# A change to a kernel

A Trainium2 kernel in raw Bass. Each change is traced through the code before it is run; then its result is given, and at the end why.

## The inputs

From the reference program:

~~~python
D_MODEL = 1024
BATCH = 1
SEQ = 256
DEPTH = 2
CHUNK = 64
Q_BLOCK = 128
HEAD_DIM = 64
D_MIX = D_MODEL
A_HEADS = 6
A_LEFT_CHUNKS = 8
A_REL_MAX = 128
A_NUM_REL = CHUNK + A_REL_MAX
B_HEADS = 5
IDX_HEADS = 8
IDX_DIM = 32
TOPK_MAX = 256
C_HEADS = 5
C_Q_RANK = 384
C_KV_RANK = 256
C_NOPE = 64
C_ROPE = 32
C_V = 64
D_FF = 2816
ROPE_THETA = 10000.0
EPS = 1e-6
NEG = -1e30
A_W = A_HEADS * HEAD_DIM
B_W = B_HEADS * HEAD_DIM
C_W = C_HEADS * C_V
IN_SIZES = (A_W, A_W, A_W, B_W, B_W, B_W, IDX_HEADS * IDX_DIM, IDX_DIM, IDX_HEADS,
            C_Q_RANK, C_KV_RANK, C_ROPE)
D_IN = 3 * A_W + 3 * B_W + IDX_HEADS * IDX_DIM + IDX_DIM + IDX_HEADS + C_Q_RANK + C_KV_RANK + C_ROPE
DEPTH_2 = 1
CTX_LEN = 256
GRID_W = 64
ML_WIDTH = D_MODEL // 2
ML_HEADS = 4
ML_HEAD_DIM = ML_WIDTH // ML_HEADS
ML_CHUNK = 128
GLA_WIDTH = D_MODEL - ML_WIDTH
GLA_HEADS = 4
GLA_DV = GLA_WIDTH // GLA_HEADS
GLA_KEY_WIDTH = GLA_WIDTH // 2
GLA_DK = GLA_KEY_WIDTH // GLA_HEADS
GLA_RANK = 16
def setup_inputs(seed=0):
    out = dict(first_inputs(seed))
    for name, value in second_inputs(seed + 1).items():
        if name != "x":
            out[name + "_2"] = value
    return out
def setup_inputs(seed=0):
    import zlib
    import numpy as np
    out = dict(_drawn_inputs(seed))
    spreads = {}
    factors = {'a_rel_bias': 3.405,
     'c_q_norm': 8.0,
     'c_kv_norm': 6.835,
     'ffn2_norm': 3.423,
     'b_mod_2': 2.813,
     'norm1_g_2': 7.836,
     'ml_norm_g_2': 64.0,
     'gla_alpha_b_2': 7.131,
     'gla_norm_g_2': 21.65,
     'norm2_g_2': 52.08,
     'norm_f_g_2': 8.463,
     'ml_conv_w_2': 6.406}
    for name, (base, spread) in spreads.items():
        noise = np.random.default_rng([zlib.crc32(name.encode()), seed]).standard_normal(out[name].shape)
        drawn = base * np.exp(spread * noise) if base else spread * noise
        out[name] = jnp.asarray(drawn.astype(out[name].dtype))
    for name, factor in factors.items():
        out[name] = (out[name] * factor).astype(out[name].dtype)
    return out
~~~

## The kernel

This version passes the check below. Parts that the changes do not touch are left out, as marked.

~~~python
import numpy as np
import concourse.bass as bass
from concourse import mybir
from contextlib import ExitStack
F32 = mybir.dt.float32
U32 = mybir.dt.uint32
F32R = mybir.dt.float32r
ALU = mybir.AluOpType
ACT = mybir.ActivationFunctionType
AX = mybir.AxisListType
NEG = -1e30
LOW = -3e38
EPS = 1e-6
# ... lines 14 to 18 left out
        self.sem, self.n, self.k = sem, 0, 0
    def up(self):
        self.n += 1
        return self.sem, 1
    def last(self):
        return self.sem, self.n
    def next(self):
        self.k += 1
        return self.sem, self.k
# ... lines 28 to 30 left out
    def up(self):
        self.n += 16
        return self.sem, 16
    def next(self):
        self.k += 16
        return self.sem, self.k
# ... lines 37 to 53 left out
        self.stage, self.freed, self.after = stage, freed, after
def build(nc, A, out):
    ctx = ExitStack()
    with ctx:
# ... lines 58 to 64 left out
        PB = [BANK_PAIRS[i // 2][:, i % 2 * 512:(i % 2 + 1) * 512] for i in range(8)]
        NS, SLOT, BIGN = 5, 2240, 18468
        with (nc.sbuf_tensor("RAW", [128, NS * SLOT], F32) as RAW, nc.sbuf_tensor("HTF", [128, 8192], F32) as HTF,
              nc.sbuf_tensor("BIG", [128, BIGN], F32) as BIG, nc.sbuf_tensor("HIF", [128, NS * SLOT], F32) as HIF):
# ... lines 69 to 80 left out
        MODC = sb("MODC", 128, 64)
        SM = sb("SM", 128, 256)
        ONES = sb("ONES", 128, 128)
# ... lines 84 to 86 left out
        v_step, s_step = sig("v_step"), sig("s_step")
# ... lines 88 to 92 left out
        MEM = [(RAW, HIGH, LOWS, i * SLOT, i * SLOT) for i in range(NS)] + \
# ... lines 94 to 96 left out
        first_high, first_low = sig("first_high"), sig("first_low")
# ... lines 98 to 102 left out
        out_done, bank_full, query_done = sig("out_done"), sig("bank_full"), sig("query_done")
        TILES, tenant = [], [None] * NX
        def plan(src, shape, freed, after, split=True, stage=None, slots=NS):
# ... lines 106 to 111 left out
            raw, high, low, a, c = MEM[i]
# ... lines 113 to 179 left out
        SECOND = plan_second()
# ... lines 181 to 196 left out
        made = {"high": 0, "low": 0}
        def highs(e, t):
            highs_upto(e, FAR_HIGH[t.n])
        def highs_upto(e, n):
            while made["high"] < n:
                u = TILES[made["high"]]
                made["high"] += 1
                if u.split:
                    e.wait_ge(slot_in[u.slot].sem, 16 * u.visit)
                    e.activation(u.h, u.raw, ACT.Copy).then_inc(*high_done.up())
        def lows(e, t):
            lows_upto(e, FAR_LOW[t.n])
        def lows_upto(e, n):
            while made["low"] < n:
                u = TILES[made["low"]]
                made["low"] += 1
# ... lines 213 to 215 left out
        def high_piece(e, t, x):
            q = slice(4 * x, 4 * x + 4)
            made["high"] = t.n + 1
# ... lines 219 to 222 left out
            e.activation(t.h[:, q, :], t.raw[:, q, :], ACT.Copy).then_inc(*(high_done if x else first_high).up())
        def low_piece(e, t, x):
            q = slice(4 * x, 4 * x + 4)
            made["low"] = t.n + 1
# ... lines 227 to 230 left out
            e.tensor_tensor(t.l[:, q, :], t.raw[:, q, :], t.h[:, q, :].bitcast(F32),
                            ALU.subtract).then_inc(*(low_done if x else first_low).up())
        def tile_ready(e, t):
# ... lines 234 to 240 stand in the diff
            e.tensor_tensor(t.l[:, q, :], t.raw[:, q, :], t.h[:, q, :].bitcast(F32),
                            ALU.subtract).then_inc(*(low_done if x else first_low).up())
        def mm3(e, o, ls, rs, first=0, end=None):
# ... lines 244 to 278 left out
        def setup_tensor(e):
            e.wait_ge(ones_done.sem, 1)
            for _ in range(8):
                e.matmul(PB[4][:, 0:128], ONES[:, :], ONES[:, :], start=True, stop=True)
            e.wait_ge(ident_in.sem, 16)
        def setup_vector(e):
            e.memset(ONES[:, :], 1.0).then_inc(*ones_done.up())
# ... lines 286 to 289 left out
        sq_done, ms_done, rs_done = sig("sq_done"), sig("ms_done"), sig("rs_done")
        hn_v, hn_s = sig("hn_v"), sig("hn_s")
        sqrt_tried = sig("sqrt_tried")
        turned, ht_high, ht_low, ht_shift = sig("turned"), sig("ht_high"), sig("ht_low"), sig("ht_shift")
# ... lines 294 to 302 stand in the diff
        def squares_pieces(e, pieces, hn):
            for b, lo, hi, arrived in pieces:
                e.wait_ge(*arrived)
                e.activation(hn[:, b, lo:hi], X[:, b, lo:hi], ACT.Square, scale=1.0 / 32,
                             accum_out=SQ[:, 2 * b + (lo > 0):2 * b + (lo > 0) + 1]).then_inc(*sq_done.up())
        def sqrt_scalar(e, dst):
            e.wait_ge(*ms_done.next())
            e.activation(dst, dst, ACT.Sqrt).then_inc(*rs_done.up())
        counted = {"sq": 0}
        def rstd_vector(e, pieces):
# ... lines 313 to 315 left out
            e.scalar_tensor_tensor(RSTD, parts[:, 0, :], EPS, parts[:, 1, :], ALU.add, ALU.add).then_inc(*v_step.up())
            e.wait_ge(*v_step.last())
            e.reciprocal(RSTD, RSTD).then_inc(*ms_done.up())
        def rstd_of(e, views, n, dst, junk):
            for i, v in enumerate(views):
                x = e.tensor_tensor_reduce(out=junk[:, i * n:(i + 1) * n], in0=v, in1=v, scale=1.0, scalar=0.0,
                                           op0=ALU.mult, op1=ALU.add, accum_out=dst[:, i:i + 1])
            x.then_inc(*v_step.up())
            e.wait_ge(*v_step.last())
            e.tensor_scalar(dst, dst, 1.0 / n, EPS, ALU.mult, ALU.add).then_inc(*v_step.up())
            e.wait_ge(*v_step.last())
            e.reciprocal(dst, dst).then_inc(*ms_done.up())
        def normed_vector(e, pieces, hn):
            rstd_vector(e, pieces)
            e.wait_ge(*rs_done.next())
# ... lines 331 to 333 left out
        def normed_scalar(e, pieces, ready, x_before, hn, halves=0):
# ... lines 335 to 337 left out
            e.wait_ge(*rs_done.last())
            for j in range(4):
                q = slice(j * 256, (j + 1) * 256)
                e.activation(hn[:, 0, q], X[:, 0, q], ACT.Copy, scale=RSTD[:, 0:1]).then_inc(*hn_s.up())
# ... lines 342 to 368 left out
        def turn_scalar(e, gain, banks, arriving=None):
            turn_count["s"] += 1
            for kc in range(8):
                e.wait_ge(turned.sem, 8 * (turn_count["s"] - 1) + kc + 1)
                hd, _, ps = turned_views(kc, banks)
                e.activation(hd, ps, ACT.Copy, scale=1.0 if gain is None else gain(kc)).then_inc(*ht_high.up())
# ... lines 375 to 398 left out
        def turn_shifted_scalar(e, name):
            turn_count["s"] += 1
            for kc in range(8):
                e.wait_ge(*ht_shift.next())
                e.activation(HTH[:, kc, 0:256], HTF[:, 4096 + kc * 512:4096 + kc * 512 + 256],
                             ACT.Copy).then_inc(*ht_high.up())
# ... lines 405 to 450 left out
        def first_down(e, x):
# ... lines 452 to 456 left out
            e.tensor_tensor(t.l[:, x, :], t.raw[:, x, :], t.h[:, x, :].bitcast(F32),
                            ALU.subtract).then_inc(*(low_done if x else first_low).up())
# ... lines 459 to 467 left out
        def ffn_tensor(e, i):
            base = 22 * i
            context = i == 3
# ... lines 471 to 479 left out
            def down(f):
                w, c = FFN[i]["down"][f // 2], f % 3
                if (i, f) == (0, 0):
                    e.wait_ge(first_low.sem, 3)
# ... lines 484 to 497 left out
            for f in range(22):
# ... lines 499 to 503 left out
                if f == 0 and i == 0:
# ... lines 505 to 507 left out
                    for x in range(2):
                        e.wait_ge(*(low_done if x else first_low).at(1))
# ... lines 510 to 515 left out
                    e.wait_ge(first_low.sem, 2)
# ... lines 517 to 548 left out
        def ffn_vector(e, i):
# ... lines 550 to 552 left out
            context = i == 3
# ... lines 554 to 571 left out
            def modulation(t, n, w):
                if w == 0:
                    e.wait_ge(slot_in[t.slot].sem, 16 * t.visit)
                for h in range(2):
                    c, rows = 48 * w + 2 * n + h, t.raw[:, h, :]
                    x = e.tensor_tensor_reduce(out=F_HN[:, h, :] if n < 8 and w == 0 else rows, in0=rows, in1=CROW[w],
                                               scale=1.0, scalar=0.0, op0=ALU.mult, op1=ALU.add,
                                               accum_out=MODC[:, c:c + 1])
# ... lines 580 to 648 left out
        def ffn_scalar(e, i):
# ... lines 650 to 652 left out
            context = i == 3
# ... lines 654 to 697 left out
        bias_in, bias_masked = arrival("bias_in"), sig("bias_masked")
# ... lines 699 to 731 left out
        SHIFT, EXPSUM, RECIP = (SM[:, x:x + 2 * n].rearrange("p (a b) -> p a b", b=2)
# ... lines 733 to 760 left out
        PAIRS = []
# ... lines 762 to 1155 left out
        def hybrid_scalar(e, l):
# ... lines 1157 to 1162 left out
            for what, *a in ORDER:
                if what == "prod":
# ... lines 1165 to 1174 left out
                    e.activation(H[:, b, j * 280:(j + 1) * 280], prod_bank(n), ACT.Copy,
                                 scale=RSTD[:, b:b + 1]).then_inc(*win_read.up())
# ... lines 1177 to 1197 left out
                elif what == "score":
# ... lines 1199 to 1206 left out
                    for b in range(2):
                        x = e.activation(P_EXP[:, i % 2, PART[b]], score_bank(i)[:, PART[b]], ACT.Exp,
                                         scale=1.0 if PAIRS[i][2] is None else -1.0, bias=SHIFT[:, i % 2, b:b + 1], accum_out=EXPSUM[:, i % 4, b:b + 1])
# ... lines 1210 to 1251 left out
        bank_read_v, bank_read_s = sig("bank_read_v"), sig("bank_read_s")
# ... lines 1253 to 1256 left out
        MO = reg(2, 512)
# ... lines 1258 to 1262 left out
        AT_K = reg.at
        KTOK = reg(4, 512)
        VA = reg(4, 4, 129)
        GV, GR, GQ, GK = reg(4, 512), reg(2, 512), reg(2, 256), reg(2, 512)
# ... lines 1267 to 1293 left out
        HM = CTXF[:, 0:4, :]
        HMV = HM.rearrange("p (b q) n -> p b q n", q=2)
# ... lines 1296 to 1357 left out
        def read_of(name):
            _, engine, *_, nth, _ = USES[USE[name]]
            return (bank_read_v if engine == "V" else bank_read_s).at(nth)
# ... lines 1361 to 1394 left out
        HEADS_BEFORE, OT_BEFORE, MASKED_BEFORE = 28, 16, 2
        hm_done, mask_done = sig("hm_done"), sig("mask_done")
# ... lines 1397 to 1596 left out
        def mixer_vector(e):
# ... lines 1598 to 1703 left out
            def outputs_divided(n):
# ... lines 1705 to 1720 left out
                x.then_inc(*hm_done.up())
# ... lines 1722 to 1728 left out
            e.wait_ge(*read_of("VC0"))
            e.wait_ge(*read_of("VC1"))
            e.tensor_tensor(GT, GATES[:, :, 0:16], GB.unsqueeze(1).broadcast_to([128, 4, 16]), ALU.add).then_inc(*v_step.up())
# ... lines 1732 to 1787 left out
            for f in range(2):
                bv = BB[:, 1, f, :].rearrange("p (c t) -> p c t", t=64)
                lv = LA[:, 1, f, :].rearrange("p (c t) -> p c t", t=64)
                context = slice(256, 512)
# ... lines 1792 to 1806 left out
            e.wait_ge(*read_of("VD1"))
# ... lines 1808 to 1810 left out
            e.wait_ge(*read_of("GK0"))
# ... lines 1812 to 1865 left out
        def mixer_scalar(e):
# ... lines 1867 to 1871 left out
            def silu(dst, h):
                e.wait_ge(*conv_done.next())
                e.activation(dst[:, h, :], dst[:, h, :], ACT.Silu).then_inc(*conv_silu.up())
# ... lines 1875 to 1884 left out
            def own_keys(n):
                for p in range(2):
# ... lines 1887 to 1889 left out
                    e.activation(PS1[:, 2 * p:2 * p + 2, :].rearrange("p h t -> p (h t)"), PB[4 + p][:, 0:258],
                                 ACT.Copy).then_inc(*intra_read.up())
# ... lines 1892 to 1895 left out
            e.wait_ge(*read_of("LA11"))
            e.activation(BB, LA, ACT.Abs).then_inc(*s_step.up())
            e.wait_ge(*s_step.last())
            e.activation(BB, BB, ACT.Exp, scale=-1.0).then_inc(*s_step.up())
# ... lines 1900 to 1902 left out
            e.activation(LF_, LF_, ACT.Exp, scale=-1.0).then_inc(*s_step.up())
            e.wait_ge(*s_step.last())
            e.activation(BB, BB, ACT.Ln, bias=ONES[:, 0:1]).then_inc(*fn_out.up())
            e.activation(LF_, LF_, ACT.Ln, bias=ONES[0:8, 0:1]).then_inc(*fn_out.up())
# ... lines 1907 to 1924 left out
            def decay_powers(d):
# ... lines 1926 to 1931 left out
                e.activation(QQ[d], DIFF, ACT.Exp, scale=1.0 / 16).then_inc(*s_step.up())
                e.wait_ge(*s_step.last())
                e.activation(KK[d], DIFF, ACT.Exp, scale=-1.0 / 16)
                e.activation(QE[d], BB[:, d, :, 0:256], ACT.Exp, scale=1.0 / 16).then_inc(*gla_exp.up())
# ... lines 1936 to 1955 left out
            e.activation(IDENTR, IDENT, ACT.Copy)
            for d in range(2):
                for x in range(2):
                    y = e.activation(MASKR[d][:, x, :].rearrange("p (i t) -> p i t", i=2),
                                     MASK[:, d, :].unsqueeze(1).broadcast_to([128, 2, 128]), ACT.Copy)
# ... lines 1961 to 1972 left out
            own_keys(1)
            evacuate(e, "S", "GR10")
            own_keys(2)
# ... lines 1976 to 1981 stand in the diff
        copy_full, copy_s, copy_v = sig("copy_full"), sig("copy_s"), sig("copy_v")
        pair_full, pair_done = sig("pair_full"), sig("pair_done")
        add_full, carried, carry_read = sig("add_full"), sig("carried"), sig("carry_read")
        keep = Region(BIG, AT_A, AT_A + 3084 + 5120)
        KST = [keep(4, 256)]
        keep.at += 8
        KST.append(keep(4, 256))
        AT_PLACE = keep(4, 512)
        AT = [[shaped(AT_PLACE[:, 2 * d + b, :], (4, 128)) for b in range(2)] for d in range(2)]
        SS = [[keep(2, 128) for n in range(4)] for d in range(2)]
        CHUNKS = [[4, 5, 6, 7, 0, 1, 2, 3], [7, 6, 5, 4, 3, 2, 1, 0]]
        squares, oo_done, gated = sig("squares"), sig("oo_done"), sig("hg_done")
        MOD_ROWS = nc.dram_tensor("mod_rows", (2, 1024), F32, kind="Internal").ap()
        OO = BIG[:, AT_K + 2048:AT_K + 4096].rearrange("p (b n) -> p b n", b=2)
        R8 = SM[:, 224:240]
        TT = BIG[:, BIGN - 2048:BIGN - 1024]
        assert TT.shape[1] == 1024 and BIGN - 2048 == AT_K + 2048 + 2064 + 2048 + 1024
        def outputs_of(h, b):
            return PB[6 + h][:, b * 256:(b + 1) * 256]
# ... lines 2001 to 2004 left out
        def gla_tensor(e):
# ... lines 2006 to 2010 left out
            for d in (1, 0):
                if d == 0:
                    e.wait_ge(*read_of("GR10"))
                    e.wait_ge(*read_of("GR11"))
                    e.wait_ge(hm_done.sem, 4)
                for g in (1, 0):
# ... lines 2017 to 2019 left out
                    x.then_inc(*copy_full.up())
            def pairs(b):
                s = slice(b * 128, (b + 1) * 128)
                for d in range(2):
                    for f in range(2):
                        for h in range(2):
                            r = slice(64 * h, 64 * h + 64)
                            y = e.matmul(PB[4 + h][:, (2 * d + f) * 128:(2 * d + f + 1) * 128], KK[d][r, f, s], QQ[d][r, f, s],
                                         start=True, stop=True)
# ... lines 2029 to 2039 stand in the diff
                        for h in range(2):
                            k, v = f * 128 + 64 * h, f * 256 + 128 * h
                            y = e.matmul(PB[2 * d + 1][64 * h:64 * h + 64, f * 128:(f + 1) * 128], KST[d][:, b, k:k + 64],
                                         GV[:, b, v:v + 128], start=b == 2, stop=b == 3)
                y.then_inc(*add_full.up())
            def add(n):
                for f in range(2):
                    for d in range(2):
                        b, x = CHUNKS[d][n] // 2, CHUNKS[d][n] % 2
                        for h in range(2):
                            r, k, v = slice(64 * x, 64 * x + 64), f * 128 + 64 * h, f * 256 + 128 * h
                            y = e.matmul(state_bank(d, n)[64 * h:64 * h + 64, f * 128:(f + 1) * 128], KST[d][r, b, k:k + 64],
                                         GV[r, b, v:v + 128], start=True, stop=True)
                        if f == 1:
                            y.then_inc(*add_full.up())
            def carry(n):
                for d in range(2):
# ... lines 2057 to 2062 left out
                    for f in range(2):
                        for h in range(2):
                            r, c = slice(64 * h, 64 * h + 64), (2 * b + f) * 128
                            y = e.matmul(PB[6 + h][64 * x:64 * x + 64, c:c + 128], QE[d][r, f, ch * 64:(ch + 1) * 64],
                                         SS[d][n - 4][r, f, :], start=False,
# ... lines 2068 to 2096 stand in the diff
                    gm = GM[:, d, :].unsqueeze(1).broadcast_to([128, 2, 128])
                    av = [AT[d][b].rearrange("p (f x) t -> p f x t", x=2)[:, :, x, :] for x in range(2)]
                    for x in range(2):
                        pv = PB[4 + x][:, d * 256:(d + 1) * 256].rearrange("p (h t) -> p h t", h=2)
                        y = e.copy_predicated(av[x], gm.bitcast(U32), pv)
                y.then_inc(*pair_done.up())
            def update(n):
                for d in range(2):
# ... lines 2105 to 2108 left out
                    else:
                        e.wait_ge(carried.sem, 2 * (n - 4) + d + 1)
                    for f in range(2):
# ... lines 2112 to 2155 stand in the diff
            e.tensor_scalar(r, r, 1.0 / 128, EPS, ALU.mult, ALU.add).then_inc(*v_step.up())
            e.wait_ge(*v_step.last())
            e.reciprocal(r, r).then_inc(*ms_done.up())
        TURN_MIX = (4, 5, 1, 3)
        def mix_turn(e):
            e.wait_ge(*oo_done.next())
            for kc in range(4):
                if kc == 0:
                    e.wait_ge(pair_done.sem, 2)
                elif kc == 2:
                    e.wait_ge(carried.sem, 6)
                for b in range(2):
                    last = e.transpose(PB[TURN_MIX[kc]][:, b * 128:b * 128 + 128], OO[:, b, kc * 128:(kc + 1) * 128], IDENT)
                last.then_inc(*turned.up())
        def mix_turn_scalar(e):
            for kc in range(4):
                e.wait_ge(turned.sem, 8 * turn_count["s"] + kc + 1)
                hd, _, ps = turned_views(kc, TURN_MIX)
                e.activation(hd, ps, ACT.Copy, scale=mixed_gain(kc)).then_inc(*ht_high.up())
# ... lines 2175 to 2191 left out
        OG = [[OO[:, b, 512:1024].rearrange("p (f h n) -> p f h n", f=2, h=2)[:, :, h, :] for h in range(2)] for b in range(2)]
        GRG = [[GR[:, b, :].rearrange("p (f h n) -> p f h n", f=2, h=2)[:, :, h, :] for h in range(2)] for b in range(2)]
        def mix_out_vector(e):
            def gate(b):
                for h in (1, 0):
                    if h == 0:
                        e.wait_ge(squares.sem, 2 + 2 * b)
# ... lines 2199 to 2230 stand in the diff
            lower(1)
            for j in range(1, 4):
                mix_update(e, 0, j)
            first_norm_vector(e)
# ... lines 2235 to 2245 stand in the diff
                    if 4 * b + k > 1:
                        e.wait_ge(ot_low.sem, OT_BEFORE + 4 * b + k - 1)
                    e.activation(HTH[:, 4 + k, b * 128:(b + 1) * 128], turned_of(b, k), ACT.Copy,
                                 scale=mixed_gain(4 + k)).then_inc(*ot_high.up())
# ... lines 2250 to 2258 stand in the diff
                w = SECOND["out"][j]
                return mm3(e, mix_bank(b, j), turned_halves(slice(b * 128, (b + 1) * 128)),
                           weight_halves(w, slice(0, 256)), first, end)
            def gla_turn(b):
                e.wait_ge(oo_done.sem, 2 + b)
                for k in range(4):
                    last = e.transpose(turned_of(b, k), OO[:, b, 512 + k * 128:640 + k * 128], IDENT)
# ... lines 2266 to 2296 stand in the diff
        def mix_second(e, j):
            mm3(e, mix_bank(1, j), turned_halves(slice(128, 256)),
                weight_halves(SECOND["out"][j], slice(0, 256))).then_inc(*out_done.up())
# ... lines 2300 to 2312 left out
        own = Region(BIG, 0, 1024)
        WK, CD, OH = own(2, 256), own(2, 16, 16), reg(4, 16, 16)
# ... lines 2315 to 2331 left out
        assert [t.slot for t in SECOND["wq"]] == [4, SECOND["out"][0].slot]
# ... lines 2333 to 2369 left out
        for i, before in freed[:258]:
# ... lines 2371 to 2374 left out
        assert HALF_0 not in PLACE_OF[250:258]
# ... lines 2376 to 2386 left out
        def peer_tensor(e):
# ... lines 2388 to 2422 left out
            def turned_back(b):
# ... lines 2424 to 2427 left out
                x.then_inc(*copy_full.up())
# ... lines 2429 to 2456 left out
            for g, (p, j) in enumerate(GATHERS):
# ... lines 2458 to 2470 left out
                if g == GAIN_AT:
                    e.wait_ge(gain_in.sem, 32)
                    for h in range(2):
                        x = e.matmul(PB[4 + h][:, :], ONES[0:1, :], FNG_ROW[:, h * 512:(h + 1) * 512], start=True, stop=True)
# ... lines 2475 to 2481 stand in the diff
                    if g == 254:
                        e.wait_ge(row_in[PLACE_OF[v]].sem, 16 * VISIT[v])
                    else:
# ... lines 2485 to 2496 left out
        def rstd_of_block(e, b, n):
# ... lines 2498 to 2500 left out
            e.scalar_tensor_tensor(r, SQ[:, 2 * b:2 * b + 1], EPS, SQ[:, 2 * b + 1:2 * b + 2], ALU.add,
                                   ALU.add).then_inc(*v_step.up())
            e.wait_ge(*v_step.last())
            e.reciprocal(r, r).then_inc(*ms_done.up())
        def first_norm_vector(e):
            rstd_of_block(e, 0, 2)
            e.wait_ge(*rs_done.next())
# ... lines 2508 to 2510 left out
        def peer_vector(e):
# ... lines 2512 to 2536 left out
            def selection_alone(b, h, n):
                i = h % 2
                rows_ = [128, 2, 16, 16]
                own = slice(2 * i, 2 * i + 2)
# ... lines 2541 to 2585 left out
            def gates(p, which):
                b, own = p // 4, heads_of(p, which)
# ... lines 2588 to 2591 left out
            def piece():
# ... lines 2593 to 2598 left out
                if kind == "norm":
                    own = heads_of(p, first)
# ... lines 2601 to 2603 left out
                    e.tensor_reduce(SM[:, 0:n], gw, AX.X, ALU.add).then_inc(*v_step.up())
                    e.wait_ge(*v_step.last())
                    e.reciprocal(SM[:, 8:8 + n], SM[:, 0:n]).then_inc(*v_step.up())
# ... lines 2607 to 2641 left out
            def gated(b, h, src, sem):
# ... lines 2643 to 2646 left out
            def block_sum(b):
# ... lines 2648 to 2671 left out
                for h in range(2):
                    e.wait_ge(row_mixed.sem, 128)
                    e.wait_ge(*v_step.last())
                    gated(b, h, PB[4 * b + h][:, :], sum_done)
            def block_out(b):
                d = SM[:, 16 + 2 * b:17 + 2 * b]
                counted["sq"] += 2
                e.wait_ge(sq_done.sem, counted["sq"])
                e.scalar_tensor_tensor(d, d, EPS, SM[:, 17 + 2 * b:18 + 2 * b], ALU.add, ALU.add).then_inc(*v_step.up())
                e.wait_ge(*v_step.last())
                if b:
                    counted["sq"] += 1
                    e.wait_ge(sq_done.sem, counted["sq"])
                    e.tensor_tensor(d, d, SM[:, 20:21], ALU.add).then_inc(*v_step.up())
# ... lines 2686 to 2692 stand in the diff
                    e.scalar_tensor_tensor(X[:, b, q], X[:, b, q], d, FNG[:, q], ALU.mult, ALU.mult).then_inc(*y_done.up())
            def in_turn(x):
                x.then_inc(*v_step.up())
                e.wait_ge(*v_step.last())
            def decoded(lo, n, places, shift, mask):
                rows_ = [128, 2, n, places]
                own, bi = slice(lo, lo + n), BI[:, 0, lo:lo + n].bitcast(U32)
                oh = OH[:, 0:2, lo:lo + n, 0:places]
                e.tensor_scalar(I1[:, 0, 0, own].bitcast(U32), bi, shift, None, ALU.logical_shift_right)
                in_turn(e.tensor_scalar(I1[:, 1, 0, own].bitcast(U32), bi, mask, None, ALU.bitwise_and))
                in_turn(e.tensor_copy(I1F[:, 0:2, own], I1[:, :, 0, own].bitcast(U32)))
                in_turn(e.tensor_tensor(oh, I1F[:, 0:2, own].unsqueeze(3).broadcast_to(rows_),
                                        IO16[:, 0:places].unsqueeze(1).unsqueeze(1).broadcast_to(rows_), ALU.is_equal))
                in_turn(e.tensor_tensor(oh, oh, TIF[:, :, 0, 0:places].unsqueeze(2).broadcast_to(rows_), ALU.mult))
                in_turn(e.tensor_reduce(ID[:, 0:2, own], oh, AX.X, ALU.add))
                own = slice(max(lo, 1), lo + n)
                e.scalar_tensor_tensor(IDX[:, 0, own], ID[:, 0, own], 128.0, ID[:, 1, own], ALU.mult,
# ... lines 2710 to 2747 left out
            for g, (p, j) in enumerate(GATHERS):
                b, c = p // 4, 32 * (p % 4) + j
                if g % 128 == 0:
                    e.wait_ge(copy_full.sem, 5 + b)
                e.wait_ge(row_in[PLACE_OF[g]].sem, 16 * VISIT[g])
                u = PLACES[PLACE_OF[g]][:, 0:1024]
                e.tensor_tensor_reduce(out=u, in0=u, in1=H2[b], scale=1.0, scalar=0.0,
                                       op0=ALU.mult, op1=ALU.add, accum_out=AV[:, b, c:c + 1]).then_inc(*dot_done.up())
# ... lines 2756 to 2765 left out
        def peer_scalar(e):
            def squares_of(b, lo, hi, n):
                e.wait_ge(x_done.sem, X_MIX + n)
                e.activation(HN[b][:, lo // 256:hi // 256, :], X[:, b, lo:hi].rearrange("p (i n) -> p i n", n=256), ACT.Square,
                             scale=1.0 / 32, accum_out=SQ[:, 2 * b + (lo > 0):2 * b + (lo > 0) + 1]).then_inc(*sq_done.up())
# ... lines 2771 to 2773 left out
            def score(u):
                j, b = UNITS[u]
                if u == 0:
                    for x in range(2):
                        e.wait_ge(*score_full.next())
                        e.activation(SC[:, 0, x, :], PB[6 + x][:, 0:128], ACT.Copy).then_inc(*score_read.up())
# ... lines 2780 to 2783 left out
                e.activation(SC[:, j, :, :], shaped(score_bank_of(u)[:, 0:256], (2, 128)), ACT.Copy).then_inc(*score_read.up())
            def query_copy(u):
                if u == 0:
                    for c in range(2):
                        e.wait_ge(query_done.sem, c + 1)
                        e.activation(QP[:, 0, c, 0:128], PB[c][:, 0:128], ACT.Copy).then_inc(*query_read.up())
# ... lines 2790 to 2794 left out
                e.activation(QP[:, u % 2, :, 0:128], src, ACT.Copy).then_inc(*query_read.up())
# ... lines 2796 to 2804 left out
            e.wait_ge(*rs_done.last())
            for i in (0, 2):
                e.activation(HN[0][:, i, :], X[:, 0, i * 256:(i + 1) * 256], ACT.Copy,
                             scale=RSTD[:, 0:1]).then_inc(*hn_s.up())
# ... lines 2809 to 2815 left out
            def second_norm(g):
# ... lines 2817 to 2820 left out
                if g == NORMED_AT:
                    sqrt_scalar(e, RSTD[:, 1:2])
                    e.wait_ge(*rs_done.last())
                    for i in range(4):
                        e.activation(HN[1][:, i, :], X[:, 1, i * 256:(i + 1) * 256], ACT.Copy,
                                     scale=RSTD[:, 1:2]).then_inc(*hn_s.up())
# ... lines 2827 to 2832 left out
            for batch in BATCHES:
# ... lines 2834 to 2844 left out
                for x, g in enumerate(batch):
                    if g > 3:
                        e.wait_ge(row_mixed.sem, g - 3)
                    e.activation(DIAG[:, g % 4, :], IDENT, ACT.Copy, scale=AV[:, b, c + x:c + x + 1]).then_inc(*diagonal.up())
# ... lines 2849 to 2851 left out
                for g in batch:
# ... lines 2853 to 2859 left out
                    if g == GAIN_AT:
                        e.wait_ge(copy_full.sem, 7)
                        e.activation(FNG, BANK_PAIRS[2][:, :], ACT.Copy).then_inc(*copy_s.up())
                    for b in range(2):
                        if g == SUM_AT[b]:
                            sqrt_ready(e)
                            parts = ((512, 1024, 19), (0, 256, 18), (256, 512, 20)) if b else ((0, 512, 16), (512, 1024, 17))
                            for lo, hi, at in parts:
                                e.wait_ge(*sum_done.next())
                                e.activation(SQUARES[:, lo:hi], X[:, b, lo:hi], ACT.Square, scale=1.0 / 32,
                                             accum_out=SM[:, at:at + 1]).then_inc(*sq_done.up())
                            sqrt_scalar(e, SM[:, 16 + 2 * b:17 + 2 * b])
                            if b:
                                e.wait_ge(last_y_done.sem, 2)
                                e.wait_ge(*rs_done.last())
                                e.activation(X[:, 1, 512:1024], LAST_Y, ACT.Copy, scale=SM[:, 18:19]).then_inc(*copy_s.up())
        def peer_gpsimd(e):
# ... lines 2877 to 2900 left out
            for h in (1, 0):
                e.wait_ge(row_mixed.sem, USED_BY[v][1] if h else freed[258][1][1])
                e.indirect_dma_start(out=PLACES[PLACE_OF[v]][:, 1024 + h * 512:1536 + h * 512], out_offset=None,
                                     in_=A["c_experts"].rearrange("n (t w) -> (n t) w", t=4),
                                     in_offset=bass.IndirectOffsetOnAxis(ap=LAST_IDX[:, 4 + h:5 + h], axis=0)
# ... lines 2906 to 2912 stand in the diff
            def load(upto):
                nonlocal loaded
                while loaded < upto:
# ... lines 2916 to 2969 left out
            load(SECOND["wq"][0].n + 1)
# ... lines 2971 to 2978 left out
            load(SECOND["wq"][1].n + 1)
            load_query(7)
            e.wait_ge(score_full.sem, 17)
            e.dma_start(FNG_ROW, A["norm_f_g_2"]).then_inc(*gain_in.up())
# ... lines 2983 to 2989 stand in the diff
            e.wait_ge(out_sem.sem, 64)
        def tensor(e):
            setup_tensor(e)
# ... lines 2993 to 3084 left out
def tensors(nc, inputs):
# ... lines 3086 to 3094 left out
    own = [(1024, 1256), (2048, 2064), (3600, 3632), (1256, 1536), (512, 1024), (2064, 2576), (0, 512), (3088, 3344),
# ... lines 3096 to 3119 left out
~~~

## The check

Each version is built for the chip and then run in the instruction-level simulator with its race detector on. The run must end, and the outputs must be finite and agree with the reference within bounds. A version can fail by a data race, a semaphore race, a deadlock, NaN or inf, wrong values, a read of memory that it has not written, or a refusal by the build. The simulator fills memory that was never written with NaN and refuses most reads of bytes that still belong to an earlier tile.

## Change 1, to the kernel above

~~~diff
--- before.py
+++ after.py
@@ -234,7 +234,7 @@
             e.wait_ge(low_done.sem, t.splits)
         def low_half(e, t, x):
             q = slice(4 * x, 4 * x + 4)
-            assert made["low"] == t.n
+            assert made["low"] == t.n or x == 0
             if x:
                 made["low"] += 1
             e.wait_ge(high_done.sem, t.splits)
@@ -294,9 +294,9 @@
         SQ, RSTD = SM[:, 64:68], SM[:, 68:70]
         PIECES_FFN = [(0, 0, 512, 1), (1, 0, 512, 2), (0, 512, 1024, 3), (1, 512, 1024, 4)]
         PIECES_FINAL = [(0, 0, 512, 1), (0, 512, 1024, 1), (1, 0, 512, 2), (1, 512, 1024, 2)]
-        def sqrt_ready(e):
+        def sqrt_ready(e, function=ACT.Sqrt):
             e.wait_ge(*sqrt_tried.last())
-            e.activation(SM[0:1, 70:71], ONES[0:1, 0:1], ACT.Sqrt).then_inc(*sqrt_tried.up())
+            e.activation(SM[0:1, 70:71], ONES[0:1, 0:1], function).then_inc(*sqrt_tried.up())
         def squares_scalar(e, pieces, ready, x_before, hn):
             sqrt_ready(e)
             squares_pieces(e, [(b, lo, hi, ready.at(x_before + n)) for b, lo, hi, n in pieces], hn)
@@ -1976,6 +1976,7 @@
             decayed(3)
             highs_upto(e, SECOND["out"][2].n + 1)
             own_keys(3)
+            sqrt_ready(e, ACT.Sigmoid)
             evacuate(e, "S", "GR11")
         N_USES = len(USES)
         N_READ_V = sum(u[1] == "V" for u in USES)
@@ -2029,11 +2030,11 @@
                             if d == 1 and f == 1:
                                 y.then_inc(*pair_full.up())
             def own(b):
-                for d in range(2):
-                    for m in range(4):
-                        c = (2 * b + m // 2) * 128
-                        e.matmul(PB[6 + m % 2][:, c:c + 128], AT[d][b][:, m, :], GV[:, b, m * 128:(m + 1) * 128],
-                                 start=False, stop=False)
+                e.wait_ge(bias_masked.sem, MASKED_BEFORE + 3 + b)
+                for m in range(4):
+                    c = (2 * b + m // 2) * 128
+                    e.matmul(PB[6 + m % 2][:, c:c + 128], AT[0][b][:, m, :], GV[:, b, m * 128:(m + 1) * 128],
+                             start=False, stop=False)
             def context(d):
                 for f in range(2):
                     for b in (2, 3):
@@ -2068,29 +2069,30 @@
                                          stop=n == 7 and f == 1)
                     y.then_inc(*carry_read.up())
             pairs(0)
-            for d in (1, 0):
-                e.wait_ge(copy_s.sem, 2 - d)
-                context(d)
+            e.wait_ge(copy_s.sem, 1)
+            context(1)
             e.wait_ge(copy_v.sem, 2)
+            context(0)
+            e.wait_ge(copy_v.sem, 3)
             add(4)
             e.wait_ge(pair_done.sem, 1)
-            own(0)
             pairs(1)
             e.wait_ge(carried.sem, 2)
             add(5)
             carry(4)
+            own(0)
             e.wait_ge(carried.sem, 4)
             add(6)
             carry(5)
-            e.wait_ge(pair_done.sem, 2)
             own(1)
             mix_turn(e)
             carry(6)
             carry(7)
         def gla_vector(e):
-            for d in (1, 0):
-                e.wait_ge(copy_full.sem, 2 * (2 - d))
-                e.tensor_copy(KST[d][:, 0:2, :].rearrange("p b t -> p (b t)"), PB[2 * d][:, :]).then_inc(*copy_v.up())
+            for n, d, x in ((2, 1, 0), (3, 0, 1), (4, 0, 0)):
+                e.wait_ge(copy_full.sem, n)
+                e.tensor_copy(KST[d][:, 2 * x:2 * x + 2, :].rearrange("p b t -> p (b t)"),
+                              PB[2 * d + x][:, :]).then_inc(*copy_v.up())
             def masked(b):
                 e.wait_ge(pair_full.sem, 2 * b + 2)
                 for d in range(2):
@@ -2112,44 +2114,50 @@
                         y = e.scalar_tensor_tensor(SS[d][n - 3][:, f, :], SS[d][n - 4][:, f, :],
                                                    EBE[:, d, f, ch:ch + 1], bank[:, f * 128:(f + 1) * 128], ALU.mult, ALU.add)
                     y.then_inc(*carried.up())
-            e.wait_ge(*gated.next())
-            e.tensor_tensor(OO[:, :, 0:512].rearrange("p b (q n) -> p b q n", q=2), HMV,
-                            MO.rearrange("p b (q n) -> p b q n", q=2), ALU.mult)
             e.wait_ge(bias_masked.sem, MASKED_BEFORE + 1)
             masked(0)
             e.wait_ge(*squares.next())
             mean_squares(e, TT, R8[:, 0:8])
-            low_half(e, SECOND["out"][2], 0)
+            rs_done.next()
             update(4)
             masked(1)
-            e.wait_ge(*rs_done.next())
-            for b in range(2):
-                ov = OO[:, b, 0:512].rearrange("p (h t) -> p h t", h=4)
-                x = e.tensor_tensor(ov, ov, R8[:, b * 4:b * 4 + 4].unsqueeze(2).broadcast_to([128, 4, 128]), ALU.mult)
-            x.then_inc(*oo_done.up())
             update(5)
             update(6)
+            low_half(e, SECOND["out"][2], 0)
             mix_turn_vector(e)
         def gla_scalar(e):
             e.wait_ge(bank_read_v.sem, N_READ_V)
             e.activation(MO, MO, ACT.Sigmoid).then_inc(*gated.up())
-            for d in (1, 0):
-                e.wait_ge(copy_full.sem, 2 * (1 - d) + 1)
-                e.activation(KST[d][:, 2:4, :].rearrange("p b t -> p (b t)"), PB[2 * d + 1][:, :],
-                             ACT.Copy).then_inc(*copy_s.up())
+            e.wait_ge(copy_full.sem, 1)
+            e.activation(KST[1][:, 2:4, :].rearrange("p b t -> p (b t)"), PB[3][:, :], ACT.Copy).then_inc(*copy_s.up())
+            e.activation(GR, GR, ACT.Silu).then_inc(*gated.up())
+            e.wait_ge(hm_done.sem, 4)
             e.activation(TT.rearrange("p (b q n) -> p b q n", b=2, q=2), HMV, ACT.Square).then_inc(*squares.up())
             for d in (1, 0):
                 e.wait_ge(add_full.sem, 2 - d)
                 e.activation(SS[d][0].rearrange("p f t -> p (f t)"), PB[2 * d + 1][:, 0:256], ACT.Copy).then_inc(*carried.up())
             sqrt_ready(e)
             sqrt_scalar(e, R8[:, 0:8])
-            e.activation(GR, GR, ACT.Silu).then_inc(*gated.up())
+            e.wait_ge(*rs_done.last())
+            e.wait_ge(bias_masked.sem, MASKED_BEFORE + 2)
+            for b in range(2):
+                for h in range(4):
+                    ov = OO[:, b, h * 128:(h + 1) * 128]
+                    x = e.activation(ov, ov, ACT.Copy, scale=R8[:, b * 4 + h:b * 4 + h + 1])
+            x.then_inc(*oo_done.up())
             highs_upto(e, SECOND["out"][3].n + 1)
-            sqrt_ready(e)
             mix_turn_scalar(e)
         def gla_gpsimd(e):
             e.wait_ge(intra_full.sem, 8)
             e.memset(AT_PLACE, 0.0).then_inc(*bias_masked.up())
+            e.wait_ge(gated.sem, 1)
+            e.wait_ge(hm_done.sem, 4)
+            e.tensor_tensor(OO[:, :, 0:512].rearrange("p b (q n) -> p b q n", q=2), HMV,
+                            MO.rearrange("p b (q n) -> p b q n", q=2), ALU.mult).then_inc(*bias_masked.up())
+            for b in range(2):
+                both = [AT[d][b].rearrange("p m t -> p (m t)") for d in range(2)]
+                e.wait_ge(pair_done.sem, b + 1)
+                e.tensor_tensor(both[0], both[0], both[1], ALU.add).then_inc(*bias_masked.up())
         def mean_squares(e, src, r):
             e.tensor_reduce(r, src.rearrange("p (m t) -> p m t", t=128), AX.X, ALU.add).then_inc(*v_step.up())
             e.wait_ge(*v_step.last())
@@ -2199,32 +2207,27 @@
                     e.tensor_tensor(OG[b][h], outputs_of(h, b).rearrange("p (f n) -> p f n", f=2), GRG[b][h],
                                     ALU.mult).then_inc(*pair_done.up())
             def means(b):
+                r = R8[:, 8 + 4 * b:12 + 4 * b]
                 e.wait_ge(squares.sem, 3 + 2 * b)
-                mean_squares(e, TT[:, b * 512:(b + 1) * 512], R8[:, 8 + 4 * b:12 + 4 * b])
-            def scale(b):
-                e.wait_ge(*rs_done.next())
-                e.wait_ge(pair_done.sem, 2 * b + 4)
-                for h in range(2):
-                    rv = R8[:, 8 + 4 * b + 2 * h:10 + 4 * b + 2 * h]
-                    x = e.tensor_tensor(OG[b][h], OG[b][h], rv.unsqueeze(2).broadcast_to([128, 2, 128]), ALU.mult)
-                x.then_inc(*oo_done.up())
+                e.tensor_scalar(r, r, 1.0 / 128, EPS, ALU.mult, ALU.add).then_inc(*v_step.up())
+                e.wait_ge(*v_step.last())
+                e.reciprocal(r, r).then_inc(*ms_done.up())
+                rs_done.next()
             def lower(b):
                 for k in range(4):
                     s = slice(b * 128, (b + 1) * 128)
                     e.wait_ge(ot_high.sem, OT_BEFORE + 4 * b + k + 1)
                     e.scalar_tensor_tensor(HTL[:, 4 + k, s], turned_of(b, k), mixed_gain(4 + k),
                                            HTH[:, 4 + k, s].bitcast(F32), ALU.mult, ALU.subtract).then_inc(*ot_low.up())
-            e.wait_ge(*gated.next())
+            e.wait_ge(gated.sem, 2)
             e.wait_ge(carry_read.sem, 8)
             gate(0)
-            low_half(e, SECOND["out"][2], 1)
             means(0)
             low_half(e, SECOND["out"][3], 0)
-            scale(0)
+            low_half(e, SECOND["out"][2], 1)
             gate(1)
+            lower(0)
             means(1)
-            lower(0)
-            scale(1)
             low_half(e, SECOND["out"][3], 1)
             e.wait_ge(mixer_in.sem, 192)
             mix_update(e, 0, 0)
@@ -2235,11 +2238,20 @@
             mix_update(e, 1, 0)
         def mix_out_scalar(e):
             def square(b):
-                t = TT[:, b * 512:(b + 1) * 512].rearrange("p (h n) -> p h n", h=2)
                 for h in range(2):
-                    if h or b:
-                        e.wait_ge(pair_done.sem, 2 * b + 2 + h)
-                    e.activation(t[:, h, :], outputs_of(h, b), ACT.Square).then_inc(*squares.up())
+                    for f in range(2):
+                        m = 4 * b + 2 * h + f
+                        x = e.activation(TT[:, m * 128:(m + 1) * 128], outputs_of(h, b)[:, f * 128:(f + 1) * 128], ACT.Square,
+                                         accum_out=R8[:, 8 + m:9 + m])
+                    x.then_inc(*squares.up())
+            def scale(b):
+                e.wait_ge(*rs_done.last())
+                e.wait_ge(pair_done.sem, 2 * b + 4)
+                for h in range(2):
+                    for f in range(2):
+                        og, m = OG[b][h][:, f, :], 8 + 4 * b + 2 * h + f
+                        x = e.activation(og, og, ACT.Copy, scale=R8[:, m:m + 1])
+                x.then_inc(*oo_done.up())
             def raise_(b):
                 e.wait_ge(heads_turned.sem, HEADS_BEFORE + b + 1)
                 for k in range(4):
@@ -2250,9 +2262,11 @@
             e.wait_ge(carry_read.sem, 8)
             square(0)
             sqrt_scalar(e, R8[:, 8:12])
+            scale(0)
             square(1)
             raise_(0)
             sqrt_scalar(e, R8[:, 12:16])
+            scale(1)
             raise_(1)
         def mix_out_tensor(e):
             def part(b, j, first, end):
@@ -2266,31 +2280,30 @@
                 last.then_inc(*heads_turned.up())
             e.wait_ge(carried.sem, 8)
             for j in range(4):
-                if j < 3:
+                if j < 2:
                     tile_ready(e, SECOND["out"][j])
                 else:
-                    e.wait_ge(first_low.sem, 6)
+                    e.wait_ge(first_low.sem, 3 + j)
                 if j == 0:
                     for k in range(4):
                         e.wait_ge(ht_low.sem, 8 * turn_count["p"] + k + 1)
                         part(0, j, k, k + 1)
-                elif j < 3:
+                else:
+                    if j == 3:
+                        gla_turn(0)
                     part(0, j, 0, 4)
-                else:
-                    part(0, j, 0, 2)
-                    gla_turn(0)
-                    part(0, j, 2, 4)
             for j in range(4):
                 if j == 0:
                     for k in range(4, 8):
                         e.wait_ge(ot_low.sem, OT_BEFORE + k - 3)
                         x = part(0, j, k, k + 1)
                     x.then_inc(*out_done.up())
-                    gla_turn(1)
                 else:
-                    if j == 3:
+                    if j > 1:
                         tile_ready(e, SECOND["out"][j])
                     part(0, j, 4, 8).then_inc(*out_done.up())
+                    if j == 1:
+                        gla_turn(1)
             e.wait_ge(ot_low.sem, OT_BEFORE + 8)
             e.wait_ge(x_done.sem, X_MIX + 3)
             mix_second(e, 0)
@@ -2475,7 +2488,7 @@
                     x.then_inc(*copy_full.up())
                 b = p // 4
                 if g == 128:
-                    e.wait_ge(copy_s.sem, 3)
+                    e.wait_ge(copy_s.sem, 2)
                 e.wait_ge(*diagonal.next())
                 if g in LAST_V:
                     v = LAST_V[g]
@@ -2686,7 +2699,7 @@
                     e.wait_ge(*v_step.last())
                 e.reciprocal(d, d).then_inc(*ms_done.up())
                 e.wait_ge(*rs_done.next())
-                e.wait_ge(copy_s.sem, 3)
+                e.wait_ge(copy_s.sem, 2)
                 e.wait_ge(*sum_done.last())
                 for h in range(2 - b):
                     q = slice(h * 512, (h + 1) * 512)
@@ -2906,7 +2919,7 @@
                                      ).then_inc(*row_in[PLACE_OF[v] if h else HALF_0].up())
             e.wait_ge(dot_done.sem, 256)
             e.wait_ge(sum_done.sem, 3)
-            e.wait_ge(copy_s.sem, 3)
+            e.wait_ge(copy_s.sem, 2)
             e.tensor_tensor(LAST_Y[:, 256:512], X[:, 1, 768:1024], FNG[:, 768:1024], ALU.mult).then_inc(*last_y_done.up())
         def sync(e):
             loaded = 1
@@ -2983,7 +2996,7 @@
             for i in range(4):
                 b, q = i // 2, slice(i % 2 * 512, (i % 2 + 1) * 512)
                 if i == 3:
-                    e.wait_ge(copy_s.sem, 4)
+                    e.wait_ge(copy_s.sem, 3)
                 else:
                     e.wait_ge(y_done.sem, i + 1)
                 e.dma_start(out[0, b * 128:(b + 1) * 128, q], X[:, b, q]).then_inc(*out_sem.up())
~~~

### Trace

1. Hunks in order.
   - `low_half`: the assert is relaxed for x == 0.
   - `sqrt_ready` gets a function argument, and `mixer_scalar` calls it with Sigmoid before `evacuate(e, "S", "GR11")`.
   - `own(b)`: waits `bias_masked` MASKED_BEFORE+3+b, uses AT[0] only, writes banks 6 and 7.
   - `gla_tensor`: `own(0)` moves behind `carry(4)`, and the waits around the contexts become `copy_s` 1 and `copy_v` 2, 3.
   - `gla_vector`: three KST copies. The OO product and the row scaling leave, and `low_half` moves.
   - `gla_scalar`: one KST copy, Silu of GR moved early, `hm_done` 4, row scaling of OO, one `sqrt_ready` removed.
   - `gla_gpsimd`: OO product and two AT sums.
   - `mix_out_vector`: `means` loses its reduction, `scale` leaves, `lower(0)` moves.
   - `mix_out_scalar`: `square` uses accum_out into R8 and loses its `pair_done` waits; `scale` is added.
   - `mix_out_tensor`: order and waits change.
   - Four later `copy_s` constants drop by one.

2. Does `own(b)` see the summed AT? Pool increments `bias_masked` at the memset (+1), the OO product (+2), sum b=0 (+3) and sum b=1 (+4). Each sum waits `pair_done` b+1, raised by masked(b). `own(0)` waits +3 and `own(1)` waits +4. Pool operands are all SBUF, so they are legal. AT[0]+AT[1] times the same GV equals the two old products. The memset is awaited by Vector through +1, so the sums follow it.

3. Do the KST counts agree? Vector copies on copy_full 2, 3, 4 from banks 2, 1, 0, giving `copy_v` 1, 2, 3. Scalar copies bank 3 on copy_full 1, giving `copy_s` 1. context(1) overwrites bank 3 after `copy_s` 1. context(0) needs KST[0][2:4] and bank 1, and waits `copy_v` 2. add(4) waits 3. These close. The later increments of `copy_s` become 2 (gain) and 3 (last y), matching the new constants.

4. Is there a cycle between `own(1)`, `mix_turn` and the scaling? The scaling on Scalar waits `rs_done` and `bias_masked` +2. The latter needs `gated` 1 and `hm_done` 4, both earlier. ms_done for R8[0:8] comes before update(4) on Vector. The scaling needs no later Tensor work, so `oo_done` 1 arrives.

5. Can the Pool product damage VA? OO starts at AT_K+2048, where VA stood. `hm_done` 4 comes after the divided outputs, which need the VA matmuls. The added wait serves this.

6. Silu of GR: what orders it after the evacuations that write GR? The last line of `mixer_scalar` is `evacuate(e, "S", "GR11")`. Then `gla_scalar` waits `bank_read_v` N_READ_V, runs Sigmoid on MO, waits `copy_full` 1, copies bank 3, then `e.activation(GR, GR, ACT.Silu)`.
   In `gla_tensor` the waits for `read_of("GR10")` and `read_of("GR11")` stand under `if d == 0`, while the loop begins with d = 1. So copy_full 1 is raised before Tensor waits for GR11. Formerly Scalar waited `2 * (1 - d) + 1` = 3 for d = 0 before Silu, and 3 lies behind GR11's completion. That chain is gone. `hm_done` 4 is waited for only after Silu, and it is Vector's semaphore.
   The write and the read are both on ScalarE. The Trainium skill's VectorE page says a same-engine read-after-write is not made safe by program order and reports a stale ScalarE accumulator operand. The kernel itself guards such pairs: `sqrt_ready` waits `sqrt_tried.last()` merely to rewrite one scratch element. Two activations lie between here, which shortens the physical exposure but adds no semaphore order. Lines 2006 to 2010 are left out and could hold another wait; the printed `d == 0` waits would then be redundant.

7. Removed `pair_done` waits in `square`: what did they guard? `outputs_of(h, b)` is PB[6+h]. Vector's gate(0) starts with h = 1 on bank 7, then waits `squares` 2 before h = 0 on bank 6. Scalar's square(0) reads bank 6, then formerly waited `pair_done` 3 before bank 7. Now it goes on to bank 7 with no wait on gate(0) h=1. Both streams are released by `carry_read` 8, and Vector alone has a further `gated` 2 and whatever precedes it in its queue. Nothing orders the two reads of bank 7. The Trainium skill's PSUM page counts a ScalarE read against a VectorE read of one bank and quadrant as a collision.
   For b = 1, scale(0) waits `pair_done` 4, which covers bank 6 and all of gate(0). Then square(1) h=1 reads bank 7 with gate(1) h=1 unordered. This is a second suspect pair, twice. Whether the check's detector flags two reads is not shown, although the old code guarded both sides.

8. Counts of `squares`: 1 in `gla_scalar`, 2 and 3 in square(0), 4 and 5 in square(1). means(0) waits 3 and means(1) waits 5. The accumulated columns m = 4b+2h+f land at R8[8+m], and scale reads the same index. Values are right, since the sum of 128 squares is what the reduction gave.

9. Half tiles: x == 0 halves raise `first_low` in the order out[2], out[3], so 3+j gives 5 and 6, the latter as in the old constant. The x == 1 halves go out[2], out[3], and the assert holds. The second loop's `tile_ready` for j > 1 covers both.

10. Deadlock in `mix_out`? Vector's lower(0) needs raise_(0), which needs gla_turn(0), `oo_done` 2 and scale(0). gate(1) needs square(1) h=0, issued before raise_(0). means(1) follows lower(0), and Scalar's second sqrt follows raise_(0). gla_turn(1) comes after j = 1 and needs `oo_done` 3. No cycle appears.

11. Weighing: counters, values and progress close. Two orderings do not. The GR read after the GR11 evacuation lost the copy_full 3 chain and would be met first; the bank 7 reads of Scalar and Vector lost their wait. Both are the same kind of fault, so a race report is the forecast. The doubt lies in the left-out lines and in how strictly the detector treats read pairs.

Verdict before the run: it fails with a data race (chance of passing: 36 in 100).

### Result

The version failed with a data race.

~~~text
RaceCondition: Single-core race (core 0)
READ(BIG) without proper synchronization with prior op WRITE(BIG) which is Activation instruction #692, but this READ is only synchronized with Activation instructions through #690.
Prior Instruction I-16429 : ACT Activation wait:S[bank_full]>=45 out=[dt.float32@BIG_set+16164:[[18468, 128], [1, 256]]] in=[dt.float32@PB0_set+512:[[1024, 128], [1, 256]], 0, 1, 0] func=ActivationFunctionType.Copy  update:S[bank_read_s]++1
Current Instruction I-16434 : ACT Activation out=[dt.float32@BIG_set+15396:[[18468, 128], [1, 1024]]] in=[dt.float32@BIG_set+15396:[[18468, 128], [1, 1024]], 0, 1, 0] func=ActivationFunctionType.Silu  update:S[hg_done]++1
~~~

## Trying a fix

Step 6 found it: I-16434, Silu of GR, reads what I-16429, Activation #692 (the GR11 evacuation), wrote at BIG+16164; order reaches only #690. Scalar needs `read_of("GR11")`, not the delaying copy_full 3. Step 7's bank 7 read pairs lost their wait too; `square` regains it for h = 1.

~~~diff
--- before.py
+++ after.py
@@ -2131,4 +2131,5 @@
             e.wait_ge(copy_full.sem, 1)
             e.activation(KST[1][:, 2:4, :].rearrange("p b t -> p (b t)"), PB[3][:, :], ACT.Copy).then_inc(*copy_s.up())
+            e.wait_ge(*read_of("GR11"))
             e.activation(GR, GR, ACT.Silu).then_inc(*gated.up())
             e.wait_ge(hm_done.sem, 4)
@@ -2240,4 +2241,6 @@
             def square(b):
                 for h in range(2):
+                    if h:
+                        e.wait_ge(pair_done.sem, 2 * b + 3)
                     for f in range(2):
                         m = 4 * b + 2 * h + f
~~~

The GR11 increment is issued earlier on Scalar, so its wait cannot block. `pair_done` 3 and 5 come from gate(0) and gate(1) at h = 1, neither of which needs the square that waits; no cycle follows. No count changes. The main risk is a hidden race: Square now writes TT after `hm_done` 4 without the old copy_full 3, and left-out lines decide who last used those bytes. Chance of passing: 66 in 100.

The patched version passed the check.

The run confirms that the version with both waits passes; it was not run on a chip. The wait for GR11 cures the reported fault and leaves the Silu at its earlier place in ScalarE's queue. The `pair_done` hunk was not tested alone, so its need in the check is not proven; it gives up the overlap of the two bank 7 reads. "Cannot block" is too strong: the wait can hold ScalarE until the evacuation completes, but it cannot deadlock.

## Why change 1 failed

A read needs to be ordered after a write on its own engine too, by a wait or an explicit drain; that is the rule behind the race message. Before the change, the count of 3 on `copy_full` carried that order through TensorE. Harm on a chip is unclear: the VectorE page does not let queue order make such a pair safe, yet one intervening DVE op removed the stale read it measured, and two activations lie between here.

The trace in hindsight. The forecast of a data race was right, and step 6 decided it. That step left open that unseen lines of `gla_tensor` might hold another wait; the message closes that. Step 5 leans on left-out lines for what `hm_done` 4 implies.

Step 7's second suspicion, unordered ScalarE and VectorE reads of bank 7, is absent from the patched version, which waits for `pair_done` 3 and 5 before the h = 1 squares. For h = 0 of b = 1, `scale(0)` already waits for 4. Whether the detector would report the read pair is not shown by any run. The PSUM page says such a pair collides on a chip if the accesses coincide in one quadrant. Step 11 goes too far in calling the two the same kind of fault: the GR pair is a read after a write of the same bytes, while the bank 7 pair is two reads, which change no bytes and matter only for the bank collision.

To carry over. When an instruction moves earlier in its engine's queue, list the waits it used to stand behind and check that each producer of its operands, including one on the same engine, is still covered by a semaphore count. Check also that each use of the bytes that it overwrites is still ordered before it. When a wait between two engines' reads of a PSUM bank is removed, check that something else keeps them apart.
